# Two mixer layers with attention, convolution, latent attention and gated feed-forward blocks

A Trainium2 kernel in Tile, and a series of changes to it. Each change is traced through the code, then its result is given.

The kernel streams weights in units of eight 128 by 128 blocks, splits each into `wh` and `wl`, and forms their products from three F32R matmuls, as in `mm3`. `take` hands out blocks in code order, and `prep` calls `hook` once per unit, which resumes every pending generator in `tasks` by one step. Those generators evacuate PSUM, run softmax, convolution and gating on VectorE and ScalarE, and mark finished pieces in an `Act`'s `done` set, which `mm3` asserts. Scratch tiles share a few slots per tag as listed in `BUFS`, and PSUM has three pj slots, two S, two T and one po. `build` traces everything under `tc.manual_schedule()`, and the tracked dependencies between tiles supply the waits.

## The inputs

The reference program's inputs, by name, type and shape:

~~~text
x: float32 [1, 256, 2048]
meta: float32 [16, 2048]
norm_mix: float32 [1, 2048]
w_in: float32 [1, 2048, 6152]
b_f: float32 [1, 8]
conv_w: float32 [1, 3, 1024]
out_gain: float32 [1, 2048]
w_out: float32 [1, 2048, 2048]
norm_ffn: float32 [1, 2048]
w_gate: float32 [1, 2048, 5632]
w_up: float32 [1, 2048, 5632]
w_down: float32 [1, 5632, 2048]
final_norm: float32 [2048]
c_2: float32 [1, 2048]
ctx_2: float32 [1, 256, 2048]
c_ctx_2: float32 [2048]
w_mod_2: float32 [1, 2048, 12288]
b_mod_2: float32 [1, 12288]
g_attn_2: float32 [1, 2048]
g_ffn_2: float32 [1, 2048]
w_in_2: float32 [1, 2048, 3136]
g_q_2: float32 [1, 512]
w_uq_2: float32 [1, 512, 1536]
g_kv_2: float32 [1, 512]
w_ukv_2: float32 [1, 512, 2048]
na_rpb_2: float32 [1, 4, 15, 31]
w_fnet_2: float32 [1, 4, 128, 128]
w_out_2: float32 [1, 2048, 2048]
w_up_2: float32 [1, 2048, 11264]
conv_w_2: float32 [1, 3, 11264]
conv_b_2: float32 [1, 11264]
w_down_2: float32 [1, 5632, 2048]
g_final_2: float32 [2048]
~~~

## The kernel

This version passes the check below. Parts that the changes do not touch are left out, as marked.

~~~python
from contextlib import ExitStack
import numpy as np
import concourse.bacc as bacc
import concourse.bass as bass
import concourse.tile as tile
from concourse import mybir
from concourse.bass_utils import run_bass_kernel_spmd
F32 = mybir.dt.float32
F32R = mybir.dt.float32r
AF = mybir.ActivationFunctionType
ALU = mybir.AluOpType
AX = mybir.AxisListType
P = 128
D = 2048
KT = 16
S = 256
NM = 16
TX = S + NM
FF = 44
EPS = 1e-6
NEG = -1e30
NAS = 128 ** -0.5
MLAS = 192 ** -0.5
THIRDS = [(0, 16), (16, 30), (30, 44)]
MOD_PER_NS = 0.27e-3
LN_EXP = "natural_log_exp_and_others"
U = 8
BUFS = {
    "m0": 1, "m1": 1, "m2": 1, "m3": 1, "m4": 1, "m5": 1, "n4": 3, "s2a": 2, "s2b": 2, "s1a": 2, "s1b": 2,
    "s1c": 5, "gr": 2, "gv": 1, "gt": 1, "kr": 1, "nm": 2, "ll": 2, "mx": 2, "ca": 1, "cb": 1, "cc": 1,
}
PHASES = {"w1": 130, "w2": 264, "w3": 122, "w4": 264}
COLS = {}
def _cols():
    o = 0
    for name, n in (
        ("norm_mix", 16), ("out_gain", 16), ("norm_ffn", 16), ("final_norm", 16), ("g_attn", 16),
        ("g_ffn", 16), ("g_final", 16), ("g_q", 4), ("g_kv", 4), ("conv_w", 24), ("conv_w_2", 264),
        ("conv_b_2", 88), ("b_mod", 96), ("b_f", 1),
    ):
        COLS[name] = o
        o += n
    return o
NCOLS = _cols()
class Meter:
    def __init__(self, engine, cost):
        self.engine, self.cost, self.t = engine, cost, 0.0
    def __getattr__(self, name):
        f = getattr(self.engine, name)
        def call(*args, **kw):
            self.t += self.cost(name, args, kw)
            return f(*args, **kw)
        return call
def _free(ap):
    n = 1
    for x in ap.shape[1:]:
        n *= x
    return n
def _dve_cost(name, args, kw):
    out = args[0] if args else kw["out"]
    if name == "memset":
        return 0.0
    n = _free(args[1]) if name == "tensor_reduce" else _free(out)
    return 65 + n / (1.92 if name == "tensor_scalar" else 0.96)
def _pe_cost(name, args, kw):
    rhs = kw.get("rhs", args[1] if len(args) > 1 else None)
    n = _free(rhs)
    if name == "transpose":
        return 110.0
    if rhs.dtype == F32R:
        return 213.0 if n < 256 else 2 + n / 2.4
    return 8 + 4 * n / 2.4
class Stream:
    RAW = 4
    BUFS = 4
    LOOK = 3
    def __init__(self, nc, vector, ctx, tc, drams, hook):
        self.nc, self.vector = nc, vector
        self.drams = [(n, c) for n, cnt in PHASES.items() for c in range(cnt)]
        self.dr = drams
        self.raw_pool = ctx.enter_context(tc.tile_pool(name="wraw", bufs=self.RAW))
        self.w_pool = ctx.enter_context(tc.tile_pool(name="wsplit", bufs=self.BUFS))
        self.hook = hook
        self.order = {n: [] for n in PHASES}
        self.pos = 0
        self.loaded = 0
        self.prepped = 0
        self.raw = {}
        self.units = {}
    def load(self, n):
        while self.loaded < min(n, len(self.drams)):
            name, c = self.drams[self.loaded]
            t = self.raw_pool.tile([P, U, P], F32, tag="raw", name="raw")
            self.nc.sync.dma_start(out=t, in_=self.dr[name][c])
            self.raw[self.loaded] = t
            self.loaded += 1
    def prep(self, u):
        while self.prepped <= min(u, len(self.drams) - 1):
# ... lines 99 to 101 left out
            wh = self.w_pool.tile([P, U, P], F32R, tag="wh", name="wh")
            wl = self.w_pool.tile([P, U, P], F32R, tag="wl", name="wl")
# ... lines 104 to 109 left out
            self.hook()
    def take(self, key, look=None):
        u, i = divmod(self.pos, U)
        self.order[self.drams[u][0]].append(key)
        self.prep(u + (self.LOOK if look is None else look))
        self.pos += 1
        wh, wl = self.units[u]
        return wh, wl, i
    def pad(self):
        while self.pos % U:
            self.order[self.drams[self.pos // U][0]].append(None)
            self.pos += 1
def body(tc, d, ctx):
    nc = tc.nc
    V, A, T, G = Meter(nc.vector, _dve_cost), nc.scalar, Meter(nc.tensor, _pe_cost), nc.gpsimd
    const = ctx.enter_context(tc.tile_pool(name="const", bufs=1))
    big = ctx.enter_context(tc.tile_pool(name="big", bufs=1))
    scr = ctx.enter_context(tc.tile_pool(name="scr", bufs=1))
    pp = ctx.enter_context(tc.tile_pool(name="pp", bufs=3, space=bass.MemoryType.PSUM))
    ps2 = ctx.enter_context(tc.tile_pool(name="ps2", bufs=2, space=bass.MemoryType.PSUM))
    ps1 = ctx.enter_context(tc.tile_pool(name="ps1", bufs=1, space=bass.MemoryType.PSUM))
    tasks = []
    def tick():
        for g in list(tasks):
            try:
                next(g)
            except StopIteration:
                tasks.remove(g)
    def go(g):
        if next(g, tasks) is not tasks:
            tasks.append(g)
    def drain_until(act, k):
        while k not in act.done:
            tick()
    def drain():
        while tasks:
            tick()
    def pj():
        return pp.tile([P, 512], F32, tag="pj", name="pj")
    def st(shape, tag, dt=F32):
        return scr.tile(shape, dt, tag=tag, name=tag, bufs=BUFS[tag])
    MODW = 1024
    mod = {"i": 0, "ld": 0, "on": False, "ln": True, "n": 0, "t0": 0.0}
    mod_list = [("A", kh, ct) for kh in range(2) for ct in range(32)]
    mod_list += [("B", kh, ct) for kh in range(2) for ct in range(32, 96)]
    mod_raw = {}
    mod_bc = {}
    modx = const.tile([P, 2, 96], F32, name="modx")
    modc = const.tile([P, 2, 32], F32, name="modc")
    def mod_load_one():
        sec, kh, ct = mod_list[mod["ld"]]
        if (sec, kh) not in mod_bc:
            mod_bc.clear()
            t = st([P, MODW], "m3")
            G.dma_start(out=t, in_=d["c_bc"][kh])
            tt = None
            if sec == "A":
                tt = st([P, MODW], "m4")
                G.dma_start(out=tt, in_=d["cc_bc"][kh])
            mod_bc[sec, kh] = (t, tt)
# ... lines 170 to 173 left out
    def mod_load():
        i = mod["i"]
        while mod["ld"] < min(i + 3, len(mod_list)) and mod_list[mod["ld"]][:2] == mod_list[i][:2]:
            mod_load_one()
    def mod_gen():
        while mod["i"] < len(mod_list):
# ... lines 180 to 193 left out
            if sec == "A":
                junk = st([P, MODW], "m5", mybir.dt.bfloat16)
                V.tensor_tensor_reduce(junk, raw, tt, 1.0, 0.0, ALU.mult, ALU.add, modc[:, kh, ct:ct + 1])
                yield
            V.tensor_tensor_reduce(raw, raw, t, 1.0, 0.0, ALU.mult, ALU.add, modx[:, kh, ct:ct + 1])
            mod["i"] += 1
            if mod["i"] < len(mod_list):
                mod_load()
            yield
    mod["gen"] = mod_gen()
    def mod_one():
        next(mod["gen"], None)
    def hook():
        tick()
        V.t = max(V.t, T.t - 3000)
        if mod["on"] and mod["i"] < len(mod_list):
            while V.t + 1000 < T.t and mod["i"] < len(mod_list) and mod["n"] < (T.t - mod["t0"]) * MOD_PER_NS:
                t = V.t
                mod_one()
                if V.t == t:
                    break
                mod["n"] += 1
    ws = Stream(nc, V, ctx, tc, d, hook)
    cols = const.tile([P, NCOLS], F32, name="cols")
    A.preload_act_table_set(LN_EXP)
    nc.sync.dma_start(out=cols, in_=d["cols"])
    resid = const.tile([P, KT, TX], F32, name="resid")
    xr = resid[:, :, NM:TX]
    for g in range(4):
        nc.sync.dma_start(out=resid[:, 4 * g:4 * g + 4, :], in_=d["xT"][:, 4 * g:4 * g + 4, :])
        ws.load(g + 1)
    ident = const.tile([P, P], F32, name="ident")
    nc.sync.dma_start(out=ident, in_=d["ident"])
    ones = const.tile([P, P], F32, name="ones")
    V.memset(ones, 1.0)
    def col(name, i, n=1):
        o = COLS[name] + i
        return cols[:, o:o + n]
    class Act:
        def __init__(self, parts):
            self.parts = parts
            self.t = []
            self.done = set()
            for tl, n in parts:
                self.t += [(tl, i) for i in range(n)]
        def h(self, k, a=None, b=None):
            tl, i = self.t[k]
            return tl[:, i, 0, a:b]
        def l(self, k, a=None, b=None):
            tl, i = self.t[k]
            return tl[:, i, 1, a:b]
    def slots_a(n):
        return Act([
            (big.tile([P, 8, 2, n], F32R, tag="A1", name="A1"), 8),
            (big.tile([P, 4, 2, n], F32R, tag="A2a", name="A2a"), 4),
            (big.tile([P, 4, 2, n], F32R, tag="A2b", name="A2b"), 4),
        ])
    def slots_b(n):
        return Act([
            (big.tile([P, 8, 2, n], F32R, tag="B1", name="B1"), 8),
            (big.tile([P, 8, 2, n], F32R, tag="B2", name="B2"), 8),
        ])
    def split_from(act, k, src):
        h = act.h(k)
        A.copy(h, src)
        V.tensor_tensor(act.l(k), src, h.bitcast(F32), op=ALU.subtract)
        act.done.add(k)
    def mm3(out, tk, act, k, a, b, start, stop):
        wh, wl, i = tk
        assert k in act.done
        T.matmul(out, lhsT=wh[:, i, :], rhs=act.h(k, a, b), start=start, stop=False)
        T.matmul(out, lhsT=wh[:, i, :], rhs=act.l(k, a, b), start=False, stop=False)
        T.matmul(out, lhsT=wl[:, i, :], rhs=act.h(k, a, b), start=False, stop=stop)
    def proj(keys, act, ks, a, b, mid=None):
        pss = [pj() if i < 3 else ps2.tile([P, 512], F32, tag="S", name="S") for i in range(len(keys))]
        for n, k in enumerate(ks):
            for (w, c), ps in zip(keys, pss):
                mm3(ps[:, :b - a], ws.take((w, k, c)), act, k, a, b, n == 0, n == len(ks) - 1)
            if mid is not None:
                mid(n)
        return pss
    def proj_nat(w, act, nk, toks, c0, look=None, taken=None):
        pss = [pj() for _ in toks]
        for k in range(nk):
            if taken is None:
                tk = [ws.take((w, k, c0 + c)) for c in range(4)]
            else:
                tk = taken[k]
            wh, wl, i = tk[0]
            assert i % 4 == 0
            for t, ps in zip(toks, pss):
                xh, xl = act.h(k, P * t, P * t + P), act.l(k, P * t, P * t + P)
                T.matmul(ps, lhsT=xh, rhs=wh[:, i:i + 4, :], start=k == 0, stop=False)
                T.matmul(ps, lhsT=xh, rhs=wl[:, i:i + 4, :], start=False, stop=False)
                T.matmul(ps, lhsT=xl, rhs=wh[:, i:i + 4, :], start=False, stop=k == nk - 1)
        return pss
    def po(shape=(P, 512)):
        return ps1.tile(list(shape), F32, tag="po", name="po")
    def rsqrt(v, out):
        t = st([P, v.shape[-1]], "gt")
        A.activation(out, v, AF.Ln)
        A.activation(out, out, AF.Exp, scale=-0.5)
        A.activation(t, out, AF.Square)
        V.scalar_tensor_tensor(out=t, in0=t, scalar=-0.5, in1=v, op0=ALU.mult, op1=ALU.mult)
        V.scalar_tensor_tensor(out=out, in0=t, scalar=1.5, in1=out, op0=ALU.add, op1=ALU.mult)
    def rstd_of(ps, n, out):
        v = st([P, out.shape[-1]], "gv")
        V.tensor_scalar(v, ps, 1.0 / n, EPS, op0=ALU.mult, op1=ALU.add)
        rsqrt(v, out)
    h1 = slots_b(TX)
    acc = const.tile([P, 512], F32, name="acc")
    accs = st([P, TX], "s2b")
    def x_prep(k):
        g = col("norm_mix", k)
        h = h1.h(k)
        A.activation(h, resid[:, k, :], AF.Copy, scale=g)
        V.scalar_tensor_tensor(
            out=h1.l(k), in0=resid[:, k, :], scalar=g, in1=h.bitcast(F32), op0=ALU.mult, op1=ALU.subtract
        )
        h1.done.add(k)
        x = resid[:, k, :]
        if k == 0:
            G.tensor_tensor(acc[:, :TX], x, x, op=ALU.mult)
        elif k < 10:
            sq = st([P, TX], "s1c")
            G.tensor_tensor(sq, x, x, op=ALU.mult)
            G.tensor_tensor(acc[:, :TX], acc[:, :TX], sq, op=ALU.add)
        elif k == 10:
            A.activation(accs, x, AF.Square)
        else:
            sq = st([P, TX], "s1b")
            A.activation(sq, x, AF.Square)
            V.tensor_tensor(accs, accs, sq, op=ALU.add)
    rstds = st([P, 2, TX], "kr")
    rstd, rstd_sq = rstds[:, 0, :], rstds[:, 1, :]
    def x_stat():
        ps = po()
        T.matmul(ps[:, :TX], lhsT=ones, rhs=accs, start=True, stop=False)
        T.matmul(ps[:, :TX], lhsT=ones, rhs=acc[:, :TX], start=False, stop=True)
        rstd_of(ps[:, :TX], D, rstd)
        A.activation(rstd_sq, rstd, AF.Square)
    for k in range(KT):
        x_prep(k)
        if k in (0, 2, 5):
            ws.prep(ws.prepped)
    masks = st([P, 144 + TX], "cc")
    nc.sync.dma_start(out=masks, in_=d["masks"])
    mask0, mask1 = masks[:, 0:144], masks[:, 144:]
    sel = st([8, 8 * P], "ca")
    nc.sync.dma_start(out=sel, in_=d["sel"])
    csums = st([8, 2, 256 + TX], "cb")
    csum = [csums[:, 0, :], csums[:, 1, :]]
    V.memset(csums[:, :, 0:256], 0.0)
    y1 = slots_a(S)
    ALLK = list(range(KT))
    cs_box = {}
    def f_evac(ps):
        ft = st([8, 3, TX], "n4")
        fw = st([8, 2, TX], "n4")
        z, t, s = (ft[:, i, :] for i in range(3))
        w, q = fw[:, 0, :], fw[:, 1, :]
        V.tensor_tensor(z, ps[0:8, :TX], rstd[0:8, :], op=ALU.mult)
        V.tensor_scalar(z, z, col("b_f", 0)[0:8], None, op0=ALU.add)
        yield
        A.activation(t, z, AF.Abs)
        A.activation(t, t, AF.Tanh, scale=0.5)
        A.preload_act_table_set(LN_EXP)
        yield
        V.tensor_scalar(s, t, 3.0, None, op0=ALU.add)
        V.reciprocal(s, s)
        V.tensor_scalar(t, t, -1.0, 1.0, op0=ALU.mult, op1=ALU.add)
        V.tensor_tensor(s, s, t, op=ALU.mult)
        V.tensor_tensor(w, s, s, op=ALU.mult)
        V.tensor_scalar(q, w, 1.0 / 17.0, None, op0=ALU.mult)
        for i in range(7, 0, -1):
            V.scalar_tensor_tensor(out=q, in0=q, scalar=1.0 / (2 * i + 1), in1=w, op0=ALU.add, op1=ALU.mult)
        yield
        V.scalar_tensor_tensor(out=q, in0=q, scalar=1.0, in1=s, op0=ALU.add, op1=ALU.mult)
        V.tensor_scalar(z, z, 0.0, None, op0=ALU.min)
        V.scalar_tensor_tensor(
            out=csum[0][:, 256:], in0=q, scalar=-2.0, in1=z, op0=ALU.mult, op1=ALU.add
        )
        step, cur = 1, 0
        while step < TX:
            a, b = csum[cur], csum[1 - cur]
            V.tensor_tensor(b[:, 256:], a[:, 256:], a[:, 256 - step:256 + TX - step], op=ALU.add)
            step *= 2
            cur = 1 - cur
            if step == 16:
                yield
        cs_box["t"] = csum[cur]
    def gnorm(z, sq, j):
        yield
        yield
        yield
        ps = po()
        T.matmul(ps[:, :S], lhsT=ones, rhs=sq, start=True, stop=True)
        r = st([P, S], "gr")
        rstd_of(ps[:, :S], P, r)
        yield
        V.scalar_tensor_tensor(out=z, in0=z, scalar=col("out_gain", j), in1=r, op0=ALU.mult, op1=ALU.mult)
        split_from(y1, j, z)
    def attn1(h, q, hd):
        while "t" not in cs_box:
            yield
        for _ in range(4 if h == 0 else 2):
            yield
        cs = cs_box["t"]
        k, vt = hd[:, 0:TX], hd[:, TX:2 * TX]
        sc = []
        for i, n in ((0, 144), (1, TX)):
            ps = ps2.tile([P, 512], F32, tag="S", name="S")
            T.matmul(ps[:, :n], lhsT=q[:, P * i:P * i + P], rhs=k[:, :n], start=True, stop=False)
            T.matmul(ps[:, :n], lhsT=sel[:, P * h:P * h + P], rhs=cs[:, 256:256 + n], start=False, stop=True)
            sc.append(ps)
        tv = po()
        T.transpose(tv[:, 0:128], vt[:, 16:144], ident)
        T.transpose(tv[:, 128:256], vt[:, 144:272], ident)
        T.transpose(tv[0:16, 256:384], vt[:, 0:16], ident)
        vn = st([P, 384], "s2a")
        prob = []
        nm = st([P, 2], "nm")
        l = st([P, 2], "ll")
        for i, n in ((0, 144), (1, TX)):
            p = hd[:, 3 * TX:3 * TX + n] if i == 0 else hd[:, 2 * TX:3 * TX]
            V.tensor_tensor_reduce(
                p, sc[i][:, :n], mask0 if i == 0 else mask1, -1.0, -NEG * 10, ALU.add, ALU.min, nm[:, i:i + 1]
            )
            prob.append(p)
        A.copy(vn[:, 0:256], tv[:, 0:256])
        A.copy(vn[0:16, 256:384], tv[0:16, 256:384])
        for i, n in ((0, 144), (1, TX)):
            A.activation(
                prob[i], prob[i], AF.Exp, bias=nm[:, i:i + 1], scale=-1.0, accum_out=l[:, i:i + 1]
            )
        V.reciprocal(l, l)
        for i, n in ((0, 144), (1, TX)):
            V.tensor_scalar(prob[i], prob[i], l[:, i:i + 1], None, op0=ALU.mult)
        yield
        yield
        t0 = ps2.tile([P, 512], F32, tag="T", name="T0")
        t1 = ps2.tile([P, 512], F32, tag="T", name="T1")
        T.transpose(t0[:, 0:128], prob[0][:, 16:144], ident)
        T.transpose(t0[:, 128:256], prob[1][:, 16:144], ident)
        T.transpose(t0[:, 256:384], prob[1][:, 144:272], ident)
        T.transpose(t1[0:16, 0:128], prob[0][:, 0:16], ident)
        T.transpose(t1[0:16, 128:256], prob[1][:, 0:16], ident)
        ptm = st([P, 512 + 128], "s2b")
        pt, pm = ptm[:, 0:384], ptm[0:16, 384:640]
        A.copy(pt, t0[:, :384])
        V.tensor_copy(pm, t1[0:16, :256])
        yield
        ps = po()
        T.matmul(ps[:, :S], lhsT=vn[:, 0:128], rhs=pt[:, 0:256], start=True, stop=False)
        T.matmul(ps[:, :S], lhsT=vn[0:16, 256:384], rhs=pm, start=False, stop=False)
        T.matmul(ps[:, 128:256], lhsT=vn[:, 128:256], rhs=pt[:, 256:384], start=False, stop=True)
        o = st([P, S], "s1b")
        sq = st([P, S], "s1c")
        A.copy(o, ps[:, :S])
        A.activation(sq, ps[:, :S], AF.Square)
        yield from gnorm(o, sq, h)
    def q_evac(ps):
        q = st([P, S], "s1a")
        V.scalar_tensor_tensor(out=q, in0=ps[:, :S], scalar=NAS, in1=rstd[:, NM:], op0=ALU.mult, op1=ALU.mult)
        return q
    def kv_evac(ps, t):
        V.tensor_tensor(t, ps[:, :TX], rstd, op=ALU.mult)
    def head_tile():
        return st([P, 4 * TX], "n4")
    def first_group():
        pss = [pj() for _ in range(3)]
        keys = [("w_in_f", 0), ("w_in", 0), ("w_in", 8)]
        rng = [(0, TX), (NM, TX), (0, TX)]
        for k in ALLK:
            for (w, c), (a, b), ps in zip(keys, rng, pss):
                mm3(ps[:, :b - a], ws.take((w, k, c)), h1, k, a, b, k == 0, k == KT - 1)
            if k == 13:
                x_stat()
        return pss
    pf, pq, pk = first_group()
    q = q_evac(pq)
    hd = head_tile()
    kv_evac(pk, hd[:, 0:TX])
    go(f_evac(pf))
    mod["on"] = True
    mod["t0"] = T.t
    for h in range(8):
        if h > 0:
            q = q_evac(proj([("w_in", h)], h1, ALLK, NM, TX)[0])
            hd = head_tile()
            kv_evac(proj([("w_in", 8 + h)], h1, ALLK, 0, TX)[0], hd[:, 0:TX])
        kv_evac(proj([("w_in", 16 + h)], h1, ALLK, 0, TX)[0], hd[:, TX:2 * TX])
        go(attn1(h, q, hd))
    def conv_mix(ps, gc, u, y, box, j):
        V.tensor_tensor(u, ps[:, :258], gc, op=ALU.mult)
        V.tensor_tensor(u, u, rstd_sq[:, 14:TX], op=ALU.mult)
        yield
        A.activation(y, u[:, 2:258], AF.Copy, scale=col("conv_w", 16 + j))
        yield
        V.scalar_tensor_tensor(out=y, in0=u[:, 1:257], scalar=col("conv_w", 8 + j), in1=y, op0=ALU.mult, op1=ALU.add)
        V.scalar_tensor_tensor(out=y, in0=u[:, 0:256], scalar=col("conv_w", j), in1=y, op0=ALU.mult, op1=ALU.add)
        V.tensor_tensor(y, y, rstd[:, NM:], op=ALU.mult)
        box.append(y)
    def conv_out(ps, box, j):
        while not box:
            yield
        y = box[0]
        z = st([P, S], "s1b")
        sq = st([P, S], "s1c")
        V.tensor_tensor(z, ps[:, :S], y, op=ALU.mult)
        yield
        A.activation(sq, z, AF.Square)
        yield from gnorm(z, sq, 8 + j)
# ... lines 507 to 515 left out
    hf = slots_b(S)
    def acc_add(sq, first):
        if first:
            V.tensor_copy(acc[:, :S], sq)
        else:
            V.tensor_tensor(acc[:, :S], acc[:, :S], sq, op=ALU.add)
    def out1_evac(ps, j):
# ... lines 523 to 525 left out
        h = hf.h(j)
        sq = st([P, S], "s1c")
        A.activation(h, xr[:, j, :], AF.Copy, scale=g)
        A.activation(sq, xr[:, j, :], AF.Square)
        yield
        V.scalar_tensor_tensor(
            out=hf.l(j), in0=xr[:, j, :], scalar=g, in1=h.bitcast(F32), op0=ALU.mult, op1=ALU.subtract
        )
        hf.done.add(j)
        acc_add(sq, j == 0)
    def groups_first(n, first):
        yield list(range(first))
        for j in range(first, n):
            yield [j]
    mod["on"] = False
    for js in groups_first(KT, 5):
        mod["on"] = len(js) == 1
        mid = (lambda n: drain() if n == 14 else None) if len(js) > 1 else None
        pss = proj([("w_out", j) for j in js], y1, ALLK, 0, S, mid)
        for j, ps in zip(js, pss):
            go(out1_evac(ps, j))
    ws.pad()
    rf = st([P, S], "kr")
    def ffn1_stat():
        ps = po()
        T.matmul(ps[:, :S], lhsT=ones, rhs=acc[:, :S], start=True, stop=True)
        rstd_of(ps[:, :S], D, rf)
    def g_evac(ps, g):
        t = g["t"] = st([P, S], "s1b")
        V.tensor_tensor(t, ps[:, :S], rf, op=ALU.mult)
        yield
        A.activation(t, t, AF.Silu)
        yield
        V.tensor_tensor(t, t, rf, op=ALU.mult)
        g["done"] = True
    def u_evac(ps, g, act, i):
        while "done" not in g:
            yield
        g = g["t"]
        V.tensor_tensor(g, ps[:, :S], g, op=ALU.mult)
        yield
        h = act.h(i)
        A.copy(h, g)
        yield
        V.tensor_tensor(act.l(i), g, h.bitcast(F32), op=ALU.subtract)
        act.done.add(i)
    mod["ln"] = False
    act = slots_a(S)
    acc2 = acc
    def down1_evac(ps, j, last):
        V.tensor_tensor(xr[:, j, :], xr[:, j, :], ps[:, :S], op=ALU.add)
        if last:
            yield
            sq = st([P, 512], "s2a")
            A.activation(sq[:, 0:S], xr[:, j, :], AF.Square)
            A.activation(sq[:, S:], xr[:, j, :], AF.Square, scale=col("final_norm", j))
            yield
            if j == 0:
                V.tensor_copy(acc2, sq)
            else:
                V.tensor_tensor(acc2, acc2, sq, op=ALU.add)
    ctx_state = {}
    def mod_finish_a():
        for t, n in ((modx, 96), (modc, 32)):
            V.tensor_tensor(t[:, 0, 0:32], t[:, 0, 0:32], t[:, 1, 0:32], op=ALU.add)
            V.tensor_tensor(t[:, 0, 0:32], t[:, 0, 0:32], col("b_mod", 0, 32), op=ALU.add)
            V.scalar_tensor_tensor(
                out=t[:, 1, 0:16], in0=t[:, 0, 16:32], scalar=1.0, in1=col("g_attn", 0, 16),
                op0=ALU.add, op1=ALU.mult,
            )
    def mod_finish_b():
        V.tensor_tensor(modx[:, 0, 32:96], modx[:, 0, 32:96], modx[:, 1, 32:96], op=ALU.add)
        V.tensor_tensor(modx[:, 0, 32:96], modx[:, 0, 32:96], col("b_mod", 32, 64), op=ALU.add)
        V.scalar_tensor_tensor(
            out=modx[:, 1, 64:80], in0=modx[:, 0, 64:80], scalar=1.0, in1=col("g_ffn", 0, 16),
            op0=ALU.add, op1=ALU.mult,
        )
    def norm_group(src, r, gt, go_, sht, sho, dst, g):
        t = st([P, 4, S], "n4")
        rb = r.unsqueeze(1).to_broadcast([P, 4, S])
        V.tensor_tensor(t, src, rb, op=ALU.mult)
        yield
        for i in range(4):
            k = 4 * g + i
            A.activation(
                t[:, i, :], t[:, i, :], AF.Identity,
                scale=gt[:, go_ + k:go_ + k + 1], bias=sht[:, sho + k:sho + k + 1],
            )
            A.copy(dst.h(k), t[:, i, :])
        yield
        for i in range(4):
            k = 4 * g + i
            V.tensor_tensor(dst.l(k), t[:, i, :], dst.h(k).bitcast(F32), op=ALU.subtract)
            dst.done.add(k)
    def ctx_prep():
        mod_finish_a()
        ca = st([P, 4, S], "n4")
        for g in range(4):
            t = st([P, 4, S], "n4") if g else ca
            G.dma_start(out=t, in_=d["ctxT"][:, 4 * g:4 * g + 4, :])
            A.activation(t, t, AF.Square)
            if g:
                V.tensor_tensor(ca, ca, t, op=ALU.add)
            yield
        V.tensor_tensor(ca[:, 0:2, :], ca[:, 0:2, :], ca[:, 2:4, :], op=ALU.add)
        V.tensor_tensor(ca[:, 0, :], ca[:, 0, :], ca[:, 1, :], op=ALU.add)
        yield
        ps = po()
        T.matmul(ps[:, :S], lhsT=ones, rhs=ca[:, 0, :], start=True, stop=True)
        rc = st([P, S], "gr")
        rstd_of(ps[:, :S], D, rc)
        yield
        ch = slots_b(S)
        ctx_state["h"] = ch
        for g in range(4):
            t = st([P, 4, S], "n4")
            G.dma_start(out=t, in_=d["ctxT"][:, 4 * g:4 * g + 4, :])
            yield
            yield from norm_group(t, rc, modc[:, 1, :], 0, modc[:, 0, :], 0, ch, g)
    first = True
    for ti, (f0, f1) in enumerate(THIRDS):
        act.done.clear()
        lst = [(w, f) for f in range(f0, f1) for w in ("w_gate", "w_up")]
        g = None
        i = 0
        while i < len(lst):
            n = 5 if first else 1
            mid = (lambda n: ffn1_stat() if n == 8 else None) if first else None
            first = False
            keys = lst[i:i + n]
            pss = proj(keys, hf, ALLK, 0, S, mid)
            for (w, f), ps in zip(keys, pss):
                if w == "w_gate":
                    g = {}
                    go(g_evac(ps, g))
                else:
                    go(u_evac(ps, g, act, f - f0))
                if n > 1:
                    drain()
            i += n
        last = ti == 2
        if last:
            while mod["i"] < len(mod_list):
                mod_one()
            A.preload_act_table_set(LN_EXP)
            go(ctx_prep())
        for j in range(KT):
            ps = pj()
            for k in range(f0, f1):
                if k == f1 - 1 and j == 0:
                    drain_until(act, k - f0)
                mm3(ps[:, :S], ws.take(("w_down", k, j)), act, k - f0, 0, S, k == f0, k == f1 - 1)
            go(down1_evac(ps, j, last))
    ws.pad()
    mod_finish_b()
    xh = slots_a(S)
    def x2_norm():
        for _ in range(4):
            yield
        ps = po()
        T.matmul(ps, lhsT=ones, rhs=acc2, start=True, stop=True)
        r1 = st([P, S], "gr")
        r2 = st([P, S], "gr")
        v2 = st([P, S], "s1a")
        V.tensor_copy(v2, ps[:, S:])
        rstd_of(ps[:, :S], D, r1)
        yield
        t = st([P, S], "s1a")
# ... lines 694 to 711 left out
    def kn(h):
        return kns[h // 2][:, h % 2, :]
    def vn(t):
        return vns[t // 2][:, t % 2, :]
# ... lines 716 to 755 left out
    mla_in = big.tile([P, 16, S], F32, tag="B1", name="mla_in")
    qn, fx, cq, ckv = (mla_in[:, 4 * i:4 * i + 4, :] for i in range(4))
    y2b = big.tile([P, 8, 2, S], F32R, tag="B2", name="y2b")
    def y2_split(tl, i, src):
        h = tl[:, i, 0, :]
        A.copy(h, src)
        V.tensor_tensor(tl[:, i, 1, :], src, h.bitcast(F32), op=ALU.subtract)
    def softmax_tail(prob, l):
        V.reciprocal(l, l)
        for i in range(2):
            V.tensor_scalar(prob[i], prob[i], l[:, i:i + 1], None, op0=ALU.mult)
    def pv(prob, vsl, tl, i, gap=2):
        pts = []
        for half in range(2):
            tp = ps2.tile([P, 512], F32, tag="T", name="T0")
# ... lines 771 to 791 left out
    def na_head(h):
# ... lines 793 to 799 left out
        for qi in range(2):
            ps = ps2.tile([P, 512], F32, tag="S", name="S")
# ... lines 802 to 810 left out
    def fourier(g):
        x = fx[:, g, :]
        ps = ps2.tile([P, 512], F32, tag="S", name="S")
# ... lines 814 to 829 left out
        ps = ps2.tile([P, 512], F32, tag="T", name="T0")
        T.matmul(ps[:, :S], lhsT=wfn[:, g, :], rhs=sp, start=True, stop=True)
        y2_split(y2b, 4 + g, ps[:, :S])
    def seq(*gens):
        for g in gens:
            yield from g
            yield
# ... lines 837 to 853 left out
    def rope_apply(dst, raw):
        ps = po()
        T.matmul(ps[:, :S], lhsT=perm, rhs=raw, start=True, stop=True)
        t = st([P, S], "s1c")
        V.tensor_tensor(t, ps[:, :S], rope[:, 1, :], op=ALU.mult)
        V.tensor_tensor(dst, raw, rope[:, 0, :], op=ALU.mult)
        V.tensor_tensor(dst, dst, t, op=ALU.add)
# ... lines 861 to 869 left out
    ckvt = big.tile([P, 4, 2, 512], F32R, tag="A1", name="ckvn")
    cqt = big.tile([P, 4, 2, S], F32R, tag="A2a", name="cqn")
    ckvn, cqn = Act([(ckvt, 4)]), Act([(cqt, 4)])
    ckvn.done |= {0, 1, 2, 3}
    cqn.done |= {0, 1, 2, 3}
    def half_split(tl, i, a, src):
        h = tl[:, i, 0, a:a + S]
        A.copy(h, src)
        V.tensor_tensor(tl[:, i, 1, a:a + S], src, h.bitcast(F32), op=ALU.subtract)
# ... lines 879 to 893 left out
    def v_half(g):
        tk = [[ws.take(("uv", k, 4 * g + c), look=2 if k > 1 else None) for c in range(4)] for k in range(4)]
        if g == 0:
            t0 = big.tile([P, 4, 512], F32, tag="A2b", name="vm0")
# ... lines 898 to 910 left out
    def tick_slow():
        for g in list(slow):
            if next(g, slow) is slow:
                slow.remove(g)
    def mla_head(h, q, qr, k):
# ... lines 916 to 921 left out
        for qi in range(2):
            ps = ps2.tile([P, 512], F32, tag="S", name="S")
# ... lines 924 to 934 left out
    KQ = list(range(4))
    y2a_box["t"] = big.tile([P, 8, 2, S], F32R, tag="B1", name="y2a")
    qr = None
    v_half(0)
    for h in range(8):
# ... lines 940 to 954 left out
        slow.append(mla_head(h, q, qr, k_))
    ws.pad()
    y2 = Act([(y2a_box["t"], 8), (y2b, 8)])
    y2.done |= set(range(16))
    K2 = list(range(8, 16)) + list(range(8))
    hf2 = slots_a(S + 2)
    def out2_evac(ps, j):
        V.scalar_tensor_tensor(
            out=xr[:, j, :], in0=ps[:, :S], scalar=modx[:, 0, 32 + j:33 + j], in1=xr[:, j, :],
            op0=ALU.mult, op1=ALU.add,
        )
        yield
        sq = st([P, S], "s1c")
        g = modx[:, 1, 64 + j:65 + j]
        h = hf2.h(j, 0, S)
        A.activation(h, xr[:, j, :], AF.Copy, scale=g)
        A.activation(sq, xr[:, j, :], AF.Square)
        yield
        V.scalar_tensor_tensor(
            out=hf2.l(j, 0, S), in0=xr[:, j, :], scalar=g, in1=h.bitcast(F32), op0=ALU.mult, op1=ALU.subtract
        )
        hf2.done.add(j)
        acc_add(sq, j == 0)
    def shift_cols():
        for (tl, n), k0 in zip(hf2.parts, (0, 8, 12)):
            sh = modx[:, 0, 48 + k0:48 + k0 + n].unsqueeze(2).to_broadcast([P, n, 2])
            A.copy(tl[:, :, 0, S:S + 2], sh)
            V.tensor_tensor(tl[:, :, 1, S:S + 2], sh, tl[:, :, 0, S:S + 2].bitcast(F32), op=ALU.subtract)
    def out2_mid(n):
        if n in (1, 5, 9):
            tick_slow()
        if n == 9:
            assert not slow
    for js in groups_first(KT, 3):
        pss = proj([("w_out2", j) for j in js], y2, K2, 0, S, out2_mid if len(js) > 1 else None)
        if len(js) > 1:
            shift_cols()
        for j, ps in zip(js, pss):
            go(out2_evac(ps, j))
    ws.pad()
    rf2 = st([P, S], "gr")
    def ffn2_stat():
        ps = po()
        T.matmul(ps[:, :S], lhsT=ones, rhs=acc[:, :S], start=True, stop=True)
        rstd_of(ps[:, :S], D, rf2)
    act2 = slots_b(S)
    def conv_evac(ps, c, box):
        u = st([P, S], "s1c")
        s1 = st([P, 1], "nm")
        y = st([P, S], "s1b" if c < FF else "s1a")
        w = [col("conv_w_2", 88 * j + c) for j in range(3)]
        V.tensor_tensor(u, ps[:, :S], rf2, op=ALU.mult)
        A.copy(s1, ps[:, S:S + 1])
        yield
        A.activation(u, u, AF.Identity, bias=s1)
        A.activation(y, u, AF.Identity, scale=w[1], bias=col("conv_b_2", c))
        yield
        V.scalar_tensor_tensor(
            out=y[:, 1:], in0=u[:, 0:S - 1], scalar=w[0], in1=y[:, 1:], op0=ALU.mult, op1=ALU.add
        )
        V.scalar_tensor_tensor(
            out=y[:, :S - 1], in0=u[:, 1:S], scalar=w[2], in1=y[:, :S - 1], op0=ALU.mult, op1=ALU.add
        )
        yield
        if c < FF:
            A.activation(y, y, AF.Silu)
            box["g"] = y
            return
        V.tensor_tensor(y, y, box["g"], op=ALU.mult)
        yield
        i = box["i"]
        h = act2.h(i)
        A.copy(h, y)
        yield
        V.tensor_tensor(act2.l(i), y, h.bitcast(F32), op=ALU.subtract)
        act2.done.add(i)
    first = True
    for ti, (f0, f1) in enumerate(THIRDS):
        act2.done.clear()
        lst = [c for f in range(f0, f1) for c in (f, FF + f)]
        i = 0
        while i < len(lst):
            n = 5 if first else 1
            mid = (lambda n: ffn2_stat() if n == 8 else None) if first else None
            keys = [("w_up2", c) for c in lst[i:i + n]]
            pss = proj(keys, hf2, ALLK, 0, S + 2, mid)
            for (_, c), ps in zip(keys, pss):
                if c < FF:
                    box = {"i": c - f0}
                go(conv_evac(ps, c, box))
                if first:
                    drain()
            first = False
            i += n
        last = ti == 2
        for j in range(KT):
            ps = pj()
            for k in range(f0, f1):
                if k == f1 - 1 and j == 0:
                    drain_until(act2, k - f0)
                mm3(ps[:, :S], ws.take(("w_down2", k, j)), act2, k - f0, 0, S, k == f0, k == f1 - 1)
            V.scalar_tensor_tensor(
                out=xr[:, j, :], in0=ps[:, :S], scalar=modx[:, 0, 80 + j:81 + j], in1=xr[:, j, :],
                op0=ALU.mult, op1=ALU.add,
            )
            if last:
                if j == 0:
                    A.preload_act_table_set(LN_EXP)
                sq = st([P, S], "s1c")
                A.activation(sq, xr[:, j, :], AF.Square)
                acc_add(sq, j == 0)
                A.activation(xr[:, j, :], xr[:, j, :], AF.Copy, scale=col("g_final", j))
    ws.pad()
    ps = po()
    T.matmul(ps[:, :S], lhsT=ones, rhs=acc[:, :S], start=True, stop=True)
    r = st([P, S], "gr")
    rstd_of(ps[:, :S], D, r)
    for g in range(4):
        o = st([P, 4, S], "n4")
        V.tensor_tensor(o, xr[:, 4 * g:4 * g + 4, :], r.unsqueeze(1).to_broadcast([P, 4, S]), op=ALU.mult)
        nc.sync.dma_start(out=d["out"][:, 4 * g:4 * g + 4, :], in_=o)
    assert ws.pos == U * len(ws.drams)
    return ws.order
SHAPES = {
    "cols": [P, NCOLS], "xT": [P, KT, TX], "ctxT": [P, KT, S], "ident": [P, P], "masks": [P, 144 + TX],
    "sel": [8, 8 * P], "w_mod": [2, 96, P, 1024], "c_bc": [2, P, 1024],
    "cc_bc": [2, P, 1024], "perm": [P, P], "rope": [P, 2, S], "dftc": [P, 2 * P], "dftl": [P, 2, 2, S],
    "w_fnet": [P, 4, P], "na_bias": [4, P, 2, 512],
}
SHAPES.update({n: [c, P, U, P] for n, c in PHASES.items()})
def build():
    nc = bacc.Bacc("TRN2", target_bir_lowering=False, num_devices=1)
    d = {n: nc.dram_tensor(n, s, F32, kind="ExternalInput").ap() for n, s in SHAPES.items()}
    d["out"] = nc.dram_tensor("out", [P, KT, S], F32, kind="ExternalOutput").ap()
    with tile.TileContext(nc) as tc, ExitStack() as ctx:
        with tc.manual_schedule():
            order = body(tc, d, ctx)
    nc.finalize()
    return nc, order
def _colform(a):
    return np.ascontiguousarray(np.asarray(a).reshape(-1, P).T)
def _constants():
    c = {"ident": np.eye(P, dtype=np.float32)}
    qi = np.arange(P)
    m0 = np.zeros((P, 144), np.float32)
    m0[np.arange(144)[None, :] > qi[:, None] + NM] = NEG
    m1 = np.zeros((P, TX), np.float32)
    m1[np.arange(TX)[None, :] > qi[:, None] + NM + P] = NEG
    c["masks"] = np.concatenate([m0, m1], axis=1)
    sel = np.zeros((8, 8, P), np.float32)
    for h in range(8):
        sel[h, h] = -1.0
    c["sel"] = sel.reshape(8, 8 * P)
    perm = np.zeros((P, P), np.float32)
    for i in range(P):
        perm[i ^ 16, i] = 1.0
    c["perm"] = perm
    freqs = np.float32(10000.0) ** (-np.arange(16, dtype=np.float32) / np.float32(16))
    pos = np.arange(S)
    ang = np.zeros((64, S), np.float32)
    sgn = np.zeros((64, 1), np.float32)
    for i in range(64):
        p = pos // 64 if i < 32 else pos % 64
        ang[i] = p.astype(np.float32) * freqs[i % 16]
        sgn[i] = -1.0 if i % 32 < 16 else 1.0
# ... lines 1120 to 1130 left out
def _na_bias(rpb):
    q = np.arange(S)
    r, w = q // 64, q % 64
    start = np.clip(w - 8, 0, 64 - 16)
    inside = (w[None, :] >= start[:, None]) & (w[None, :] < start[:, None] + 16)
    rr = r[None, :] - r[:, None] + 7
    rc = np.where(inside, w[None, :] - w[:, None] + 15, 0)
    b = np.zeros((4, S, 512), np.float32)
    b[:, :, :S] = np.where(inside[None], rpb[:, rr, rc], np.float32(NEG))
    return np.ascontiguousarray(b.reshape(4, 2, P, 512).transpose(0, 2, 1, 3))
# ... lines 1141 to 1196 left out
~~~

## The check

Each version is built for the chip and then run in the instruction-level simulator with its race detector on. The run must end, and the outputs must be finite and agree with the reference within bounds. A version can fail by a data race (a PSUM bank conflict among them), a semaphore race, a deadlock, NaN or inf, wrong values, a read of memory that it has not written, or a refusal by the build. The simulator fills memory that was never written with NaN and refuses most reads of bytes that still belong to an earlier tile. Tile gives a tile its slot at its first write; tiles of one tag take their slots in the order in which the code first writes them, while other ready work may be reordered; a deadlock over slots is found when the kernel is built.

## Change 1, to the kernel above

~~~diff
--- before.py
+++ after.py
@@ -26,7 +26,7 @@
 LN_EXP = "natural_log_exp_and_others"
 U = 8
 BUFS = {
-    "m0": 1, "m1": 1, "m2": 1, "m3": 1, "m4": 1, "m5": 1, "n4": 3, "s2a": 2, "s2b": 2, "s1a": 2, "s1b": 2,
+    "m0": 1, "m1": 1, "m2": 1, "m3": 1, "m4": 1, "m5": 1, "n4": 3, "s2a": 2, "s2b": 2, "s1a": 2, "s1b": 3,
     "s1c": 5, "gr": 2, "gv": 1, "gt": 1, "kr": 1, "nm": 2, "ll": 2, "mx": 2, "ca": 1, "cb": 1, "cc": 1,
 }
 PHASES = {"w1": 130, "w2": 264, "w3": 122, "w4": 264}
@@ -272,6 +272,13 @@
             if mid is not None:
                 mid(n)
         return pss
+    def down(w, js, act, f0, f1):
+        pss = [pj() for _ in js]
+        for k in range(f0, f1):
+            drain_until(act, k - f0)
+            for j, ps in zip(js, pss):
+                mm3(ps[:, :S], ws.take((w, k, j)), act, k - f0, 0, S, k == f0, k == f1 - 1)
+        return pss
     def proj_nat(w, act, nk, toks, c0, look=None, taken=None):
         pss = [pj() for _ in toks]
         for k in range(nk):
@@ -459,7 +466,7 @@
     def kv_evac(ps, t):
         V.tensor_tensor(t, ps[:, :TX], rstd, op=ALU.mult)
     def head_tile():
-        return st([P, 4 * TX], "n4")
+        return st([P, 3 * TX + 144], "n4")
     def first_group():
         pss = [pj() for _ in range(3)]
         keys = [("w_in_f", 0), ("w_in", 0), ("w_in", 8)]
@@ -575,15 +582,16 @@
     def down1_evac(ps, j, last):
         V.tensor_tensor(xr[:, j, :], xr[:, j, :], ps[:, :S], op=ALU.add)
         if last:
-            yield
-            sq = st([P, 512], "s2a")
-            A.activation(sq[:, 0:S], xr[:, j, :], AF.Square)
-            A.activation(sq[:, S:], xr[:, j, :], AF.Square, scale=col("final_norm", j))
-            yield
-            if j == 0:
-                V.tensor_copy(acc2, sq)
-            else:
-                V.tensor_tensor(acc2, acc2, sq, op=ALU.add)
+            for i, scale in enumerate((1.0, col("final_norm", j))):
+                yield
+                sq = st([P, S], "s1c")
+                A.activation(sq, xr[:, j, :], AF.Square, scale=scale)
+                yield
+                part = acc2[:, S * i:S * i + S]
+                if j == 0:
+                    V.tensor_copy(part, sq)
+                else:
+                    V.tensor_tensor(part, part, sq, op=ALU.add)
     ctx_state = {}
     def mod_finish_a():
         for t, n in ((modx, 96), (modc, 32)):
@@ -660,8 +668,6 @@
                     go(g_evac(ps, g))
                 else:
                     go(u_evac(ps, g, act, f - f0))
-                if n > 1:
-                    drain()
             i += n
         last = ti == 2
         if last:
@@ -669,13 +675,9 @@
                 mod_one()
             A.preload_act_table_set(LN_EXP)
             go(ctx_prep())
-        for j in range(KT):
-            ps = pj()
-            for k in range(f0, f1):
-                if k == f1 - 1 and j == 0:
-                    drain_until(act, k - f0)
-                mm3(ps[:, :S], ws.take(("w_down", k, j)), act, k - f0, 0, S, k == f0, k == f1 - 1)
-            go(down1_evac(ps, j, last))
+        for js in groups_first(KT, 3):
+            for j, ps in zip(js, down("w_down", js, act, f0, f1)):
+                go(down1_evac(ps, j, last))
     ws.pad()
     mod_finish_b()
     xh = slots_a(S)
@@ -998,6 +1000,20 @@
         T.matmul(ps[:, :S], lhsT=ones, rhs=acc[:, :S], start=True, stop=True)
         rstd_of(ps[:, :S], D, rf2)
     act2 = slots_b(S)
+    def down2_evac(ps, j, last):
+        V.scalar_tensor_tensor(
+            out=xr[:, j, :], in0=ps[:, :S], scalar=modx[:, 0, 80 + j:81 + j], in1=xr[:, j, :],
+            op0=ALU.mult, op1=ALU.add,
+        )
+        if last:
+            if j == 0:
+                A.preload_act_table_set(LN_EXP)
+            yield
+            sq = st([P, S], "s1c")
+            A.activation(sq, xr[:, j, :], AF.Square)
+            A.activation(xr[:, j, :], xr[:, j, :], AF.Copy, scale=col("g_final", j))
+            yield
+            acc_add(sq, j == 0)
     def conv_evac(ps, c, box):
         u = st([P, S], "s1c")
         s1 = st([P, 1], "nm")
@@ -1042,28 +1058,13 @@
                 if c < FF:
                     box = {"i": c - f0}
                 go(conv_evac(ps, c, box))
-                if first:
-                    drain()
             first = False
             i += n
         last = ti == 2
-        for j in range(KT):
-            ps = pj()
-            for k in range(f0, f1):
-                if k == f1 - 1 and j == 0:
-                    drain_until(act2, k - f0)
-                mm3(ps[:, :S], ws.take(("w_down2", k, j)), act2, k - f0, 0, S, k == f0, k == f1 - 1)
-            V.scalar_tensor_tensor(
-                out=xr[:, j, :], in0=ps[:, :S], scalar=modx[:, 0, 80 + j:81 + j], in1=xr[:, j, :],
-                op0=ALU.mult, op1=ALU.add,
-            )
-            if last:
-                if j == 0:
-                    A.preload_act_table_set(LN_EXP)
-                sq = st([P, S], "s1c")
-                A.activation(sq, xr[:, j, :], AF.Square)
-                acc_add(sq, j == 0)
-                A.activation(xr[:, j, :], xr[:, j, :], AF.Copy, scale=col("g_final", j))
+        for js in groups_first(KT, 3):
+            for j, ps in zip(js, down("w_down2", js, act2, f0, f1)):
+                go(down2_evac(ps, j, last))
+    drain()
     ws.pad()
     ps = po()
     T.matmul(ps[:, :S], lhsT=ones, rhs=acc[:, :S], start=True, stop=True)
~~~

The change gives s1b a third slot, interleaves the first three down-projection columns through a new down, moves down1_evac's squares to s1c, shrinks head_tile, and replaces the per-evacuation drains with deferred work. Two things are to be checked: whether every add into acc2 is issued before x2_norm's matmul reads it, and whether five conv_evac openings issued back to back can proceed with two nm slots.

`down1_evac` now yields four times, and its second add into `part` comes on its fourth resume. `x2_norm` is defined after the loop that starts all sixteen evacuations, and `for _ in range(4):` with its yield precedes the matmul on `acc2`. `tick` resumes every open generator once, so the last add is traced by the fourth tick, ahead of that matmul, which therefore waits for it.

The first `w_up2` group has `n = 5`, and no tick falls between its five `go(conv_evac(ps, c, box))` calls. Each opening ends with `A.copy(s1, ps[:, S:S + 1])`, the first write of an nm tile. The reader, `A.activation(u, u, AF.Identity, bias=s1)`, stands behind a yield.

Under `tc.manual_schedule()` ScalarE thus holds five copies, then the readers. Columns 0 and 1 fill nm's two slots. Column 2's copy waits for a slot, which only column 0's or 1's reader frees. Both readers stand behind that copy in a queue that the Trainium skill ("PSUM — Partial Sum Buffer") calls strict FIFO. ScalarE can never advance.

Verdict: it deadlocks.

Result: the version deadlocked.

~~~text
DeadlockException: Deadlock detected!
Tile nm_19171 (needed by I-19174, InstTensorCopy from kernel.py::1023) is waiting for a slot of tag 'nm' (without tag= or offset=, a tile's tag is its name) of pool 'scr' (bufs=2); all of that tag's slots are held by nm_19161, nm_19166.
Tile raw_19190 (needed by I-19191, InstDMACopy from kernel.py::94) is waiting for a slot of tag 'raw' (without tag= or offset=, a tile's tag is its name) of pool 'wraw' (bufs=4); all of that tag's slots are held by raw_19044, raw_19074, raw_19104, raw_19134.
If the tiles on a line above must be live at the same time, raise bufs= for their tag or give some of them another tag.
  line 1148, in kernel: nc, order = build()
  line 1090, in build: with tile.TileContext(nc) as tc, ExitStack() as ctx:
~~~

## Change 2, to the kernel above

~~~diff
--- before.py
+++ after.py
@@ -985,7 +985,7 @@
             tick_slow()
         if n == 9:
             assert not slow
-    for js in groups_first(KT, 3):
+    for js in groups_first(KT, 5):
         pss = proj([("w_out2", j) for j in js], y2, K2, 0, S, out2_mid if len(js) > 1 else None)
         if len(js) > 1:
             shift_cols()
~~~

The change widens the first w_out2 group from three output columns to five, so proj takes two accumulators from ps2's tag S besides three from pj. Two things are to be checked: whether the mla_head steps run by out2_mid need no S slot that the open accumulators hold, and whether the five out2_evac squares get s1c slots without a circular wait.

`proj` takes `pj() if i < 3 else ps2.tile(...)`, so columns 3 and 4 occupy tag S, which has two slots. They take both at n = 0 and receive their last matmuls at n = 15. Their reader, `out2_evac`, starts after `proj` returns. For h = 7, `slow.append(mla_head(h, q, qr, k_))` only creates a generator. Its body runs from `out2_mid` at n in (1, 5, 9), where `assert not slow` demands its end, and it opens an S tile for each of two `qi`.

The head's score tile waits for an S slot. The slot waits for `out2_evac`, and that waits for the accumulators' matmuls up to n = 15. Those stand behind the head's score matmul on TensorE, where the Trainium skill ("TensorE: Matmul & The Clock Gate") states that MATMULs start and complete in program order. The circle is closed with both slots held.

Each `out2_evac` needs one s1c square, and five slots cover five columns. Those squares come after the group, which TensorE never finishes.

Verdict: it deadlocks.

Result: the version deadlocked.

~~~text
DeadlockException: Deadlock detected!
Tile S_17736 (needed by I-17737, InstMatmult from kernel.py::52) is waiting for a slot of tag 'S' (without tag= or offset=, a tile's tag is its name) of pool 'ps2' (bufs=2); all of that tag's slots are held by S_17667, S_17668.
Tile raw_17773 (needed by I-17774, InstDMACopy from kernel.py::94) is waiting for a slot of tag 'raw' (without tag= or offset=, a tile's tag is its name) of pool 'wraw' (bufs=4); all of that tag's slots are held by raw_17508, raw_17590, raw_17673, raw_17703.
If the tiles on a line above must be live at the same time, raise bufs= for their tag or give some of them another tag.
  line 1147, in kernel: nc, order = build()
  line 1089, in build: with tile.TileContext(nc) as tc, ExitStack() as ctx:
~~~

## Change 3, to the kernel above

~~~diff
--- before.py
+++ after.py
@@ -537,9 +537,7 @@
         yield list(range(first))
         for j in range(first, n):
             yield [j]
-    mod["on"] = False
-    for js in groups_first(KT, 5):
-        mod["on"] = len(js) == 1
+    for js in groups_first(KT, 3):
         mid = (lambda n: drain() if n == 14 else None) if len(js) > 1 else None
         pss = proj([("w_out", j) for j in js], y1, ALLK, 0, S, mid)
         for j, ps in zip(js, pss):
@@ -649,7 +647,7 @@
         g = None
         i = 0
         while i < len(lst):
-            n = 5 if first else 1
+            n = 3 if first else 1
             mid = (lambda n: ffn1_stat() if n == 8 else None) if first else None
             first = False
             keys = lst[i:i + n]
~~~

The change narrows the first w_out group and the first gate/up group from five columns to three, and no longer switches mod["on"] off during the former. Two things are to be checked: whether y1.done holds each k before mm3 reaches it with fewer hook calls per k, and whether acc holds all sixteen out1_evac squares when ffn1_stat reads it.

w1 has 130 × 8 = 1040 takes. `w_in_f`, 24 head columns and 16 `w_out` columns use 656, which leaves 384 for eight convolution blocks: 48 takes, or six hooks, each. `conv_mix` fills `box` in two resumes, and `conv_out` reaches `split_from` five later. The block before the last has six hooks in the last block's columns and six more among the 42 takes ahead of k = 14, against seven needed. Earlier blocks and heads have more hooks still. k = 15 depends on no hook count, because `mid` calls `drain()` after n = 14. `mod["on"]` staying true lets the hook run `mod_gen` steps in that group too, and the single generator keeps their order.

`out1_evac` calls `acc_add(sq, j == 0)` after its last yield. The three lines ahead of its printed part must consume `ps` and bind `g`, so it has at most two yields. `ws.pad()` starts the gate group on a unit boundary, and 27 takes precede `ffn1_stat` at n = 8, giving four hooks. Even column 15's add is traced before the matmul on `acc`.

Verdict: it passes the check.

Result: the version passed the check.

## Change 4, to the kernel above

~~~diff
--- before.py
+++ after.py
@@ -396,8 +396,7 @@
     def attn1(h, q, hd):
         while "t" not in cs_box:
             yield
-        for _ in range(4 if h == 0 else 2):
-            yield
+        yield
         cs = cs_box["t"]
         k, vt = hd[:, 0:TX], hd[:, TX:2 * TX]
         sc = []
@@ -476,7 +475,6 @@
     kv_evac(pk, hd[:, 0:TX])
     go(f_evac(pf))
     mod["on"] = True
-    mod["t0"] = T.t
     for h in range(8):
         if h > 0:
             q = q_evac(proj([("w_in", h)], h1, ALLK, NM, TX)[0])
~~~

The change shortens attn1's wait after cs_box is filled to one yield for every head, and leaves mod["t0"] at zero, so the hook may issue modulation steps earlier. Two things are to be checked: whether overlapping attn1 generators take the po, S and T slots without a circular wait, and whether the earlier mod_one steps find their loaded m3 and m4 tiles still valid.

Each PSUM tile of `attn1` is written and read between the same two yields: `sc` by `V.tensor_tensor_reduce`, `tv` by the copies into `vn`, `t0` and `t1` by the copies into `pt` and `pm`, the output by `A.copy(o, ps[:, :S])` and the Square, and `gnorm`'s `ps` by `rstd_of`. One step opens at most two S, two T and one po, which the slots cover. Once `cs_box` is filled, a head now takes eight resumes, and the next starts 48 takes, or six hooks, later, so two heads overlap. `tick` resumes them one after the other, so every slot's last reader stands in the code before its next writer. The waits point only backwards.

`mod_one` advances the single generator `mod["gen"]`, so an origin of zero moves its steps earlier without reordering them. `mod_load` stops unless `mod_list[mod["ld"]][:2] == mod_list[i][:2]`. New m3 and m4 tiles are therefore opened only once `mod["i"]` has entered their section, after the old section's last `V.tensor_tensor_reduce`. Each section reads its own pair.

Verdict: it passes the check.

Result: the version passed the check.

## Change 5, to the kernel above

~~~diff
--- before.py
+++ after.py
@@ -992,66 +992,50 @@
         for j, ps in zip(js, pss):
             go(out2_evac(ps, j))
     ws.pad()
-    rf2 = st([P, S], "gr")
-    def ffn2_stat():
-        ps = po()
-        T.matmul(ps[:, :S], lhsT=ones, rhs=acc[:, :S], start=True, stop=True)
-        rstd_of(ps[:, :S], D, rf2)
+    hf2 = slots_a(S)
+    drain()
+    ps = po()
+    T.matmul(ps[:, :S], lhsT=ones, rhs=acc[:, :S], start=True, stop=True)
+    r = st([P, S], "gr")
+    rstd_of(ps[:, :S], D, r)
+    for g in range(4):
+        for _ in norm_group(xr[:, 4 * g:4 * g + 4, :], r, modx[:, 1, :], 64, modx[:, 0, :], 48, hf2, g):
+            pass
     act2 = slots_b(S)
-    def conv_evac(ps, c, box):
-        u = st([P, S], "s1c")
-        s1 = st([P, 1], "nm")
-        y = st([P, S], "s1b" if c < FF else "s1a")
+    def conv_evac(ps, c, tag):
+        y = st([P, S], tag)
         w = [col("conv_w_2", 88 * j + c) for j in range(3)]
-        V.tensor_tensor(u, ps[:, :S], rf2, op=ALU.mult)
-        A.copy(s1, ps[:, S:S + 1])
-        yield
-        A.activation(u, u, AF.Identity, bias=s1)
-        A.activation(y, u, AF.Identity, scale=w[1], bias=col("conv_b_2", c))
-        yield
+        A.activation(y, ps[:, :S], AF.Identity, scale=w[1], bias=col("conv_b_2", c))
         V.scalar_tensor_tensor(
-            out=y[:, 1:], in0=u[:, 0:S - 1], scalar=w[0], in1=y[:, 1:], op0=ALU.mult, op1=ALU.add
+            out=y[:, 1:], in0=ps[:, 0:S - 1], scalar=w[0], in1=y[:, 1:], op0=ALU.mult, op1=ALU.add
         )
         V.scalar_tensor_tensor(
-            out=y[:, :S - 1], in0=u[:, 1:S], scalar=w[2], in1=y[:, :S - 1], op0=ALU.mult, op1=ALU.add
+            out=y[:, :S - 1], in0=ps[:, 1:S], scalar=w[2], in1=y[:, :S - 1], op0=ALU.mult, op1=ALU.add
         )
-        yield
-        if c < FF:
-            A.activation(y, y, AF.Silu)
-            box["g"] = y
-            return
-        V.tensor_tensor(y, y, box["g"], op=ALU.mult)
-        yield
-        i = box["i"]
-        h = act2.h(i)
-        A.copy(h, y)
-        yield
-        V.tensor_tensor(act2.l(i), y, h.bitcast(F32), op=ALU.subtract)
-        act2.done.add(i)
+        return y
     first = True
     for ti, (f0, f1) in enumerate(THIRDS):
-        act2.done.clear()
         lst = [c for f in range(f0, f1) for c in (f, FF + f)]
+        g = None
         i = 0
         while i < len(lst):
-            n = 5 if first else 1
-            mid = (lambda n: ffn2_stat() if n == 8 else None) if first else None
+            n = 3 if first else 1
+            first = False
             keys = [("w_up2", c) for c in lst[i:i + n]]
-            pss = proj(keys, hf2, ALLK, 0, S + 2, mid)
+            pss = proj(keys, hf2, ALLK, 0, S)
             for (_, c), ps in zip(keys, pss):
                 if c < FF:
-                    box = {"i": c - f0}
-                go(conv_evac(ps, c, box))
-                if first:
-                    drain()
-            first = False
+                    g = conv_evac(ps, c, "s1b")
+                    A.activation(g, g, AF.Silu)
+                else:
+                    y = conv_evac(ps, c, "s1a")
+                    V.tensor_tensor(y, y, g, op=ALU.mult)
+                    split_from(act2, c - FF - f0, y)
             i += n
         last = ti == 2
         for j in range(KT):
             ps = pj()
             for k in range(f0, f1):
-                if k == f1 - 1 and j == 0:
-                    drain_until(act2, k - f0)
                 mm3(ps[:, :S], ws.take(("w_down2", k, j)), act2, k - f0, 0, S, k == f0, k == f1 - 1)
             V.scalar_tensor_tensor(
                 out=xr[:, j, :], in0=ps[:, :S], scalar=modx[:, 0, 80 + j:81 + j], in1=xr[:, j, :],
~~~

The change normalises the second FFN's input through norm_group into a newly allocated hf2 before the up projection, and makes conv_evac inline and read PSUM directly. Two things are to be checked: whether an out2_evac still pending when hf2 is rebound avoids mixing old and new tiles, and whether each down matmul reads act2 pieces split in its own third although act2.done is never cleared.

`out2_evac` looks up `hf2` whenever a segment runs, and needs two resumes after `go`: one for the squares, one for the subtraction. Each single `w_out2` column makes 16 takes, which cross two unit boundaries and call `hook` twice, so evacuation 14 ends during column 15. `ws.pad()` calls no hook. At `hf2 = slots_a(S)` only evacuation 15 is open, stopped at its first yield, before it touches `hf2`. `drain()` runs both remaining segments on the new tiles, so `h` and `hf2.l` belong together. Its `acc_add` precedes the matmul on `acc`. The four exhausted `norm_group` calls then rewrite all sixteen pieces, number 15 included.

`split_from(act2, c - FF - f0, y)` is now called inline for every up column of the third, at indices 0 to 15 or 0 to 13. The down loop stands after that while loop and reads `k - f0` over the same range. A leftover entry in `act2.done` makes the assert trivially true, yet the last write of each piece in code order is this third's. Tracked dependencies order splits and matmuls accordingly.

Verdict: it passes the check.

Result: the version passed the check.

## Change 6, on top of change 5

~~~diff
--- before.py
+++ after.py
@@ -22,12 +22,11 @@
 NAS = 128 ** -0.5
 MLAS = 192 ** -0.5
 THIRDS = [(0, 16), (16, 30), (30, 44)]
-MOD_PER_NS = 0.27e-3
 LN_EXP = "natural_log_exp_and_others"
 U = 8
 BUFS = {
     "m0": 1, "m1": 1, "m2": 1, "m3": 1, "m4": 1, "m5": 1, "n4": 3, "s2a": 2, "s2b": 2, "s1a": 2, "s1b": 2,
-    "s1c": 5, "gr": 2, "gv": 1, "gt": 1, "kr": 1, "nm": 2, "ll": 2, "mx": 2, "ca": 1, "cb": 1, "cc": 1,
+    "s1c": 3, "gr": 2, "gv": 1, "gt": 1, "kr": 1, "nm": 2, "ll": 2, "mx": 2, "ca": 1, "cb": 1, "cc": 1,
 }
 PHASES = {"w1": 130, "w2": 264, "w3": 122, "w4": 264}
 COLS = {}
@@ -149,7 +148,7 @@
     def st(shape, tag, dt=F32):
         return scr.tile(shape, dt, tag=tag, name=tag, bufs=BUFS[tag])
     MODW = 1024
-    mod = {"i": 0, "ld": 0, "on": False, "ln": True, "n": 0, "t0": 0.0}
+    mod = {"i": 0, "ld": 0, "on": False, "ln": True}
     mod_list = [("A", kh, ct) for kh in range(2) for ct in range(32)]
     mod_list += [("B", kh, ct) for kh in range(2) for ct in range(32, 96)]
     mod_raw = {}
@@ -207,12 +206,11 @@
         tick()
         V.t = max(V.t, T.t - 3000)
         if mod["on"] and mod["i"] < len(mod_list):
-            while V.t + 1000 < T.t and mod["i"] < len(mod_list) and mod["n"] < (T.t - mod["t0"]) * MOD_PER_NS:
+            while V.t + 1000 < T.t and mod["i"] < len(mod_list):
                 t = V.t
                 mod_one()
                 if V.t == t:
                     break
-                mod["n"] += 1
     ws = Stream(nc, V, ctx, tc, d, hook)
     cols = const.tile([P, NCOLS], F32, name="cols")
     A.preload_act_table_set(LN_EXP)
@@ -231,7 +229,6 @@
         return cols[:, o:o + n]
     class Act:
         def __init__(self, parts):
-            self.parts = parts
             self.t = []
             self.done = set()
             for tl, n in parts:
@@ -265,7 +262,7 @@
         T.matmul(out, lhsT=wh[:, i, :], rhs=act.l(k, a, b), start=False, stop=False)
         T.matmul(out, lhsT=wl[:, i, :], rhs=act.h(k, a, b), start=False, stop=stop)
     def proj(keys, act, ks, a, b, mid=None):
-        pss = [pj() if i < 3 else ps2.tile([P, 512], F32, tag="S", name="S") for i in range(len(keys))]
+        pss = [pj() for _ in keys]
         for n, k in enumerate(ks):
             for (w, c), ps in zip(keys, pss):
                 mm3(ps[:, :b - a], ws.take((w, k, c)), act, k, a, b, n == 0, n == len(ks) - 1)
@@ -383,7 +380,6 @@
                 yield
         cs_box["t"] = csum[cur]
     def gnorm(z, sq, j):
-        yield
         yield
         yield
         ps = po()
@@ -965,21 +961,9 @@
         )
         yield
         sq = st([P, S], "s1c")
-        g = modx[:, 1, 64 + j:65 + j]
-        h = hf2.h(j, 0, S)
-        A.activation(h, xr[:, j, :], AF.Copy, scale=g)
         A.activation(sq, xr[:, j, :], AF.Square)
         yield
-        V.scalar_tensor_tensor(
-            out=hf2.l(j, 0, S), in0=xr[:, j, :], scalar=g, in1=h.bitcast(F32), op0=ALU.mult, op1=ALU.subtract
-        )
-        hf2.done.add(j)
         acc_add(sq, j == 0)
-    def shift_cols():
-        for (tl, n), k0 in zip(hf2.parts, (0, 8, 12)):
-            sh = modx[:, 0, 48 + k0:48 + k0 + n].unsqueeze(2).to_broadcast([P, n, 2])
-            A.copy(tl[:, :, 0, S:S + 2], sh)
-            V.tensor_tensor(tl[:, :, 1, S:S + 2], sh, tl[:, :, 0, S:S + 2].bitcast(F32), op=ALU.subtract)
     def out2_mid(n):
         if n in (1, 5, 9):
             tick_slow()
@@ -987,8 +971,6 @@
             assert not slow
     for js in groups_first(KT, 3):
         pss = proj([("w_out2", j) for j in js], y2, K2, 0, S, out2_mid if len(js) > 1 else None)
-        if len(js) > 1:
-            shift_cols()
         for j, ps in zip(js, pss):
             go(out2_evac(ps, j))
     ws.pad()
~~~

The change removes the modulation rate limit, cuts s1c to three slots, takes all of proj's accumulators from pj, drops a yield from gnorm, and deletes out2_evac's hf2 writes and shift_cols. Two things are to be checked: whether the open accumulators of every proj call fit pj's three slots, and whether every burst of s1c tiles can proceed with three slots.

`proj` now builds `pss = [pj() for _ in keys]`, and pool pp has `bufs=3`. The first `w_out` call still comes from `groups_first(KT, 5)`, so five accumulators are open through all sixteen k. At n = 0 columns 0, 1 and 2 take the three pj slots, and column 3's first matmul asks for a fourth.

That matmul waits for a slot. A slot is freed by `out1_evac`, started only after `proj` returns, and it needs a column's matmuls up to n = 15. Those stand behind column 3's first matmul on TensorE, where the Trainium skill ("TensorE: Matmul & The Clock Gate") states that MATMULs start and complete in program order. The circle is closed with three slots against five tiles. The first gate/up group, `n = 5 if first else 1`, repeats the fault but comes later in the code.

In `x_prep` each s1c square is read by the next `G.tensor_tensor`, so three slots serve all nine in turn. The five `out1_evac` squares lie after the stalled `proj` and are never reached.

Verdict: it deadlocks.

Result: the version deadlocked.

~~~text
DeadlockException: Deadlock detected!
Tile m1_4496 (needed by I-4497, InstDMACopy from kernel.py::170) is waiting for a slot of tag 'm1' (without tag= or offset=, a tile's tag is its name) of pool 'scr' (bufs=1); all of that tag's slots are held by m1_3896.
Tile wh_4184 (needed by I-4186, InstTensorCopy from kernel.py::103) is waiting for a slot of tag 'wh' (without tag= or offset=, a tile's tag is its name) of pool 'wsplit' (bufs=4); all of that tag's slots are held by wh_4038, wh_4077, wh_4110, wh_4153.
Tile pj_4151 (needed by I-4169, InstMatmult from kernel.py::51) is waiting for a slot of tag 'pj' (without tag= or offset=, a tile's tag is its name) of pool 'pp' (bufs=3); all of that tag's slots are held by pj_4148, pj_4149, pj_4150.
[cut]
~~~
